# A change to a kernel

A Trainium2 kernel in Tile. Each change is traced through the code before it is run; then its result is given, and at the end why.

## The inputs

From the reference program:

~~~python
D_MODEL = 1024
BATCH = 1
SEQ = 256
DEPTH = 2
HEAD_DIM = 64
DIFF_W = (D_MODEL * 3 // 8)
DELTA_W = (D_MODEL * 3 // 8)
CONV_CH = D_MODEL - DIFF_W - DELTA_W
DIFF_HEADS = DIFF_W // HEAD_DIM
DIFF_DIM = HEAD_DIM // 2
DELTA_HEADS = DELTA_W // HEAD_DIM
CONV_WIDTH = 31
SHORT_CONV = 3
CHUNK = 64
Q_BLOCK = 128
D_FF = 4 * D_MODEL
IN_W = 2 * CONV_CH + 3 * DIFF_W + 4 * DELTA_W + 4 * DELTA_HEADS
NORM_EPS = 1e-6
GRID_W = 64
CTX_LEN = 256
N_MIXERS = 2
N_MLA_LAYERS = (DEPTH + N_MIXERS - 1) // N_MIXERS
N_POOL_LAYERS = DEPTH // N_MIXERS
MLA_HEADS = 8
QK_NOPE_DIM = 128
QK_ROPE_DIM = 64
V_HEAD_DIM = 128
Q_LORA_RANK = 384
KV_LORA_RANK = 256
MLA_IN_DIM = Q_LORA_RANK + KV_LORA_RANK + QK_ROPE_DIM
ROPE_THETA = 10000.0
POOL_WINDOWS = (2, 4, 8, 16)
N_POOL_GROUPS = 4
POOL_GROUP_DIM = D_MODEL // N_POOL_GROUPS
PEER_HEADS = 8
PEER_N_KEYS = 128
PEER_N_EXPERTS = PEER_N_KEYS * PEER_N_KEYS
PEER_QUERY_DIM = 256
PEER_HALF = PEER_QUERY_DIM // 2
PEER_TOPK = 16
def setup_inputs(seed=0):
    out = dict(first_inputs(seed))
    for name, value in second_inputs(seed + 1).items():
        if name != "x":
            out[name + "_2"] = value
    return out
def setup_inputs(seed=0):
    import zlib
    import numpy as np
    out = dict(_drawn_inputs(seed))
    spreads = {}
    factors = {'conv_ln_b': 4.242,
     'ctx_2': 8.0,
     'c_ctx_2': 6.676,
     'b_mod_2': 3.368,
     'mla_w_in_2': 2.962,
     'mla_q_norm_2': 8.0,
     'mla_kv_norm_2': 8.0,
     'mla_w_uq_2': 5.65,
     'mla_w_ukv_2': 2.893,
     'mla_w_o_2': 2.788,
     'pool_scale_2': 5.185}
    for name, (base, spread) in spreads.items():
        noise = np.random.default_rng([zlib.crc32(name.encode()), seed]).standard_normal(out[name].shape)
        drawn = base * np.exp(spread * noise) if base else spread * noise
        out[name] = jnp.asarray(drawn.astype(out[name].dtype))
    for name, factor in factors.items():
        out[name] = (out[name] * factor).astype(out[name].dtype)
    return out
~~~

## The kernel

This version passes the check below. Parts that the changes do not touch are left out, as marked.

~~~python
import math
from contextlib import ExitStack, contextmanager
import numpy as np
import concourse.bass as bass
import concourse.tile as tile
from concourse import mybir
F32 = mybir.dt.float32
FR = mybir.dt.float32r
BF = mybir.dt.bfloat16
I32 = mybir.dt.int32
U32 = mybir.dt.uint32
AF = mybir.ActivationFunctionType
OP = mybir.AluOpType
AX = mybir.AxisListType
PSUM = bass.MemoryType.PSUM
P = 128
NT = 2
D = 1024
KC = 8
SEQ = 256
H6 = 6
EPS = 1e-6
# ... lines 23 to 75 left out
    off, cols = {}, []
# ... lines 77 to 79 left out
        off[k] = (at, at + v.shape[1])
        at += v.shape[1]
        cols.append(v)
    return off, np.concatenate(cols, axis=1)
# ... lines 84 to 102 left out
    parts = [("pre_mix", feat(inp["pre_mix_w"][l])), ("pre_mlp", feat(inp["pre_mlp_w"][l])),
             ("cw", conv_taps(inp["conv_dw_w"][l])),
             ("cb", feat(inp["conv_dw_b"][l])), ("lnw", feat(inp["conv_ln_w"][l])), ("lnb", feat(inp["conv_ln_b"][l])),
             ("subln", np.concatenate([inp["diff_subln_w"][l]] * 2)[:, None]),
             ("dnw", np.concatenate([inp["delta_norm_w"][l]] * 2)[:, None]),
             ("gcw", np.ascontiguousarray(inp["delta_conv_w"][l].reshape(3, 9, P).transpose(2, 1, 0)).reshape(P, 27))]
# ... lines 109 to 132 left out
        lo, hi = np.clip(t - w // 2, 0, SEQ), np.clip(t + w // 2, 0, SEQ)
# ... lines 134 to 192 left out
def body(tc, I, out, taps=None, parts=("b1",)):
    nc = tc.nc
    V, S, G, T, Y = nc.vector, nc.scalar, nc.gpsimd, nc.tensor, nc.sync
    taps = taps or {}
    with ExitStack() as ctx:
        cst = ctx.enter_context(tc.tile_pool(name="cst", bufs=1))
        wst = ctx.enter_context(tc.tile_pool(name="wst", bufs=1))
# ... lines 200 to 202 left out
        def ps(shape, name, tag="mm"):
            if tag == "ab":
                tag = "aabb"[turn[0] % 4]
                turn[0] += 1
            return psp.tile(shape, F32, name=name, tag=tag, bufs=BANKS[tag], padded_shape=[P, 512] if len(shape) == 2 else None)
        def acc4(name):
            return [[ps([P, 512], f"{name}{b}{j}", tag="ab"[b]) for j in range(2)] for b in range(NT)]
        def flat(ap, off, dims):
            return bass.AP(tensor=ap.tensor, offset=ap.offset + off, ap=dims)
        def bcast_row(ap, off, n):
            return flat(ap, off, [[0, P], [1, n]])
# ... lines 214 to 216 left out
            tc.cur_priority = p
            yield
            tc.cur_priority = old
        mcol = cst.tile([P, 2, 48], F32, name="mcol")
# ... lines 221 to 243 stand in the diff
                T.matmul(out_ap, a(k), b(k), start=start and i == 0, stop=stop and i == len(seq) - 1)
        def rstd(pool, ss, n, eps, m, tag, scale=None):
            v = pool.tile([P, m], F32, name="rs_v", tag=tag + "v")
            sh = pool.tile([P, m], I32, name="rs_s", tag=tag + "s")
            yi = pool.tile([P, m], I32, name="rs_y", tag=tag + "y")
            u = pool.tile([P, m], F32, name="rs_u", tag=tag + "u")
            V.tensor_scalar(v, ss, RS_K / n if scale is None else scale, RS_K * eps, op0=OP.mult, op1=OP.add)
            V.tensor_scalar(sh, v.bitcast(I32), 1, None, op0=OP.logical_shift_right)
            V.tensor_scalar(yi, sh, -1.0, float(0x5F1FFFF9 - 2 ** 31), op0=OP.mult, op1=OP.add)
            y = yi.bitcast(F32)
            def sqv():
                if m == 1:
                    V.scalar_tensor_tensor(u, y, v, y, op0=OP.mult, op1=OP.mult)
                else:
                    V.tensor_tensor(u, y, y, OP.mult)
                    V.tensor_tensor(u, u, v, OP.mult)
            sqv()
            V.scalar_tensor_tensor(y, u, -RS_A, y, op0=OP.add, op1=OP.mult)
            sqv()
            V.scalar_tensor_tensor(u, u, -10.0 / 3.0 / RS_B ** 2, u, op0=OP.add, op1=OP.mult)
            V.scalar_tensor_tensor(y, u, 5.0 / RS_B ** 4, y, op0=OP.add, op1=OP.mult)
            return y
# ... lines 266 to 280 left out
        def norm_T(wvec, hT, later=None):
            with ExitStack() as nx:
                pool = later or nx.enter_context(tc.tile_pool(name="nrm", bufs=1))
                hH, hL = hT
                ss = pool.tile([P, NT], F32, name="ss")
                rs = []
                pts = [ps([P, 2, NT, P], "pt", tag="c" if k2 == 3 else "mm") for k2 in range(KC // 2)]
                dg = None if later else pool.tile([P, NT, P], F32, name="dg")
                def power(b):
                    junk = pool.tile([P, D], BF, name="junk", tag="junk", bufs=2)
                    S.activation(junk, xt[:, b, :], AF.Square, accum_out=ss[:, b:b + 1])
                    return rstd(pool, ss[:, b:b + 1], D, EPS, 1, f"nr{b}")
                for b in range(NT):
                    if not later:
                        V.tensor_scalar(dg[:, b, :], ident, power(b), None, op0=OP.mult)
                    for k in range(KC):
                        dst, src = pts[k // 2][:, k % 2, b, :], xt[:, b, k * P:(k + 1) * P]
                        if later:
                            T.transpose(dst, src, ident)
                        else:
                            T.matmul(dst, src, dg[:, b, :], start=True, stop=True)
                for k in range(KC):
                    src = pts[k // 2][:, k % 2].rearrange("p b t -> p (b t)")
                    S.activation(hH[:, k, :], src, AF.Copy, scale=wvec[:, k:k + 1])
                    V.scalar_tensor_tensor(hL[:, k, :], src, wvec[:, k:k + 1], hH[:, k, :].bitcast(F32),
                                           op0=OP.mult, op1=OP.subtract)
                if later:
                    for b in range(NT):
                        r = power(b)
                        r2 = pool.tile([P, 1], F32, name="r2", tag=f"r2{b}")
                        r4 = pool.tile([P, 1], F32, name="r4", tag=f"r4{b}")
                        V.tensor_tensor(r2, r, r, OP.mult)
# ... lines 313 to 320 stand in the diff
                    for k in range(KC):
                        T.transpose(pts[k // 2][:, k % 2, b, :], x[:, b, k * P:(k + 1) * P], ident)
                for k2 in range(KC // 2):
                    h = pool.tile([P, 2, SEQ], F32, name="hm", tag="hm", bufs=2)
                    for kk in range(2):
                        k = 2 * k2 + kk
                        src = pts[k2][:, kk].rearrange("p b t -> p (b t)")
                        S.activation(hH[:, k, :], src, AF.Identity, scale=A[:, k:k + 1], bias=B[:, k:k + 1])
                        V.tensor_scalar(h[:, kk, :], src, A[:, k:k + 1], B[:, k:k + 1], op0=OP.mult, op1=OP.add)
                    ks = slice(2 * k2, 2 * k2 + 2)
                    V.tensor_tensor(hL[:, ks, :], h, hH[:, ks, :].bitcast(F32), OP.subtract)
# ... lines 332 to 338 stand in the diff
                Y.dma_start(vec, I[f"vec{l}"])
                def W(k):
                    a, b = V1[k]
                    return vec[:, a:b]
                rowA = lp.tile([P, 152], F32, name="rowA")
                Y.dma_start(rowA, bcast_row(I[f"row{l}"], 2048, 152))
                yp = tc.alloc_tile_pool(name=f"yp{l}", bufs=1, side="right")
                yT = (yp.tile([P, KC, SEQ], FR, name="yH"), yp.tile([P, KC, SEQ], FR, name="yL"))
                mixer(l, W, rowA, yT)
                with tc.tile_pool(name=f"ro{l}", bufs=1) as rp:
# ... lines 349 to 394 stand in the diff
                for b in bs:
                    for j in range(2):
                        sl = slice(512 * j, 512 * j + 512)
                        ts = slice(P * b, P * b + P)
                        mm3(acc[b][j], lambda k: aT[0][:, k, ts], lambda k: aT[1][:, k, ts],
                            lambda k: wh[:, sl], lambda k: wl[:, sl], [k], k == 0, k == units - 1)
            return acc
        def resid(pool, l, aT, wname, units, pw, extra=None, rs=None):
            prow = pool.tile([P, D], F32, name="prow", tag="prow", bufs=1)
            Y.dma_start(prow, bcast_row(I[f"row{l}"], R1[pw][0], D))
            acc = tok_mm(aT, I[f"{wname}{l}"], units, extra)
            for b in range(NT):
                r2, r4 = rs[b] if rs else (1.0, None)
                ss = pool.tile([P, 2], F32, name="rss", tag="rss", bufs=2)
                t = pool.tile([P, D], F32, name="rt", tag="rt", bufs=2)
                for j in range(2):
                    sl = slice(512 * j, 512 * j + 512)
                    junk = pool.tile([P, 512], BF, name="rjunk", tag="rjunk", bufs=2)
                    S.activation(junk, acc[b][j], AF.Square, accum_out=ss[:, j:j + 1])
                    V.scalar_tensor_tensor(t[:, sl], acc[b][j], r2, prow[:, sl], op0=OP.mult, op1=OP.mult)
                s2 = pool.tile([P, 1], F32, name="rs2", tag="rs2", bufs=2)
                V.tensor_tensor(s2, ss[:, 0:1], ss[:, 1:2], OP.add)
                r = rstd(pool, s2, D, EPS, 1, f"rr{b}", scale=r4)
                for j in range(2):
                    sl = slice(512 * j, 512 * j + 512)
                    V.scalar_tensor_tensor(xt[:, b, sl], t[:, sl], r, xt[:, b, sl], op0=OP.mult, op1=OP.add)
        def mixer(l, W, rowA, yT):
            mp = tc.alloc_tile_pool(name=f"mp{l}", bufs=1)
            ac = tc.alloc_tile_pool(name=f"ac{l}", bufs=1, side="right")
            hp = tc.alloc_tile_pool(name=f"hp{l}", bufs=1, side="right")
            hH, hL = hp.tile([P, KC, SEQ], FR, name="hH"), hp.tile([P, KC, SEQ], FR, name="hL")
            norm_T(W("pre_mix"), (hH, hL))
            gp = tc.alloc_tile_pool(name=f"gp{l}", bufs=1, side="right")
# ... lines 428 to 505 left out
            sc = tc.alloc_tile_pool(name=f"sc{l}", bufs=1, side="right")
            mid["yv"] = sp.tile([P, 2, 24, 64], F32, name="yv")
            mid["wT"] = sp.tile([P, 2, 3, SEQ], F32, name="wT")
            with tc.tile_pool(name=f"sv{l}", bufs=1) as sv:
# ... lines 510 to 588 left out
                        sc = ps([P, SEQ], "sc", tag="b")
# ... lines 590 to 607 left out
                    aT = pool.tile([P, 2, P], F32, name="aT", tag="aT", bufs=2)
# ... lines 609 to 770 left out
            B = sc.tile([P, 2, 8, 3, 64], F32, name="B")
# ... lines 772 to 917 left out
        def mod_start(pool, i):
            n = 2 if i == 0 else 1
            rows = pool.tile([P, n, D], F32, name="crow")
            Y.dma_start(rows.rearrange("p a d -> p (a d)"), flat(I["cc"], 0, [[0, P], [1, n * D]]))
            S.activation(rows, rows, AF.Silu)
            return rows
        def mod_unit(pool, rows, i, n):
            w = pool.tile([P, D], F32, name="mdw", tag="mdw", bufs=3)
            Y.dma_start(w, flat(I[f"w_mod{i}"], n * P * D, [[D, P], [1, D]]))
            for who in range(2 if i == 0 and n < 16 else 1):
                junk = pool.tile([P, D], BF, name="mdj", tag="mdj", bufs=1)
                dst = mctx[:, n:n + 1] if who else mcol[:, i, n:n + 1]
                V.tensor_tensor_reduce(junk, w, rows[:, who, :], 1.0, 0.0, OP.mult, OP.add, dst)
        def mod_end(pool, i):
# ... lines 932 to 939 stand in the diff
            T.transpose(pt[:48, :], mcol[:, i, :], ident)
            mr = pool.tile([48, P], F32, name="mdr", tag="mdr", bufs=1)
            S.copy(mr, pt[:48, :])
            Y.dma_start(dm, mr)
        def mod_AB(pool, i, j, ln=None, ctx_=False):
            m = mctx if ctx_ else mcol[:, i, :]
            sh, sc = m[:, 24 * j:24 * j + 8], m[:, 24 * j + 8:24 * j + 16]
            A = pool.tile([P, 8], F32, name="mA", tag=f"mA{int(ctx_)}")
            if ln is None:
                V.tensor_scalar(A, sc, 1.0, None, op0=OP.add)
                return A, sh
            B = pool.tile([P, 8], F32, name="mB", tag="mB")
            c = 32 * ln[0] + 16 * ln[1]
            V.scalar_tensor_tensor(A, sc, 1.0, lnf[:, c:c + 8], op0=OP.add, op1=OP.mult)
            V.scalar_tensor_tensor(B, sc, 1.0, lnf[:, c + 8:c + 16], op0=OP.add, op1=OP.mult)
            V.tensor_tensor(B, B, sh, OP.add)
            return A, B
        def post_norm(pool, acc, i, j, nxt=None):
# ... lines 958 to 963 left out
            if nxt:
                A, B = mod_AB(pool, nxt[0], nxt[1], (i, j))
            xn = pool.tile([P, NT, D], F32, name="xn")
            for b in range(NT):
                st = pool.tile([P, 2, 6], F32, name="pst", tag="pst", bufs=2)
                mv = pool.tile([P, 2], F32, name="pmv", tag="pmv", bufs=2)
                for q in range(2):
                    sl = slice(512 * q, 512 * q + 512)
                    t = pool.tile([P, 512], F32, name="pnt", tag="pnt", bufs=2)
                    V.tensor_tensor(t, acc[b][q], gate[:, sl], OP.mult)
                    V.scalar_tensor_tensor(xt[:, b, sl], xt[:, b, sl], 4.0 ** 0.25, t, op0=OP.mult, op1=OP.add)
                    V.bn_stats(st[:, q, :], xt[:, b, sl])
                V.bn_aggr(mv, st)
                r = rstd(pool, mv[:, 1:2], 1.0, 1e-5, 1, f"pn{b}")
                V.tensor_scalar(xn[:, b, :], xt[:, b, :], mv[:, 0:1], r, op0=OP.subtract, op1=OP.mult)
            if nxt:
                mod_T(xn, A, B, nxt[2])
# ... lines 981 to 987 stand in the diff
                Y.dma_start(g5, I["mla_g"])
                rope = mp.tile([P, NT, 2, 32], F32, name="rope")
# ... lines 990 to 996 stand in the diff
                    cos = rope[:, b, 0, None, :].to_broadcast([P, nh, 32])
                    sin = rope[:, b, 1, None, :].to_broadcast([P, nh, 32])
                    t1 = pool.tile([P, 8, 32], F32, name="rt1", tag="rt1", bufs=2)[:, :nh]
                    t2 = pool.tile([P, 8, 32], F32, name="rt2", tag="rt2", bufs=2)[:, :nh]
                    V.tensor_tensor(t1, x1, cos, OP.mult)
                    V.tensor_tensor(t2, x2, sin, OP.mult)
                    V.tensor_tensor(dst[:, :, 0:32], t1, t2, OP.subtract)
# ... lines 1004 to 1018 stand in the diff
                            ts = slice(P * b, P * b + P)
                            for j, sl in ((0, slice(0, 384)), (1, slice(384, 704))):
# ... lines 1021 to 1074 stand in the diff
                        wh = wh[:, :n].rearrange("p (k c) -> p k c", k=3)
                        wl = wl[:, :n].rearrange("p (k c) -> p k c", k=3)
                        for b in range(NT):
                            ts = slice(P * b, P * b + P)
# ... lines 1079 to 1085 stand in the diff
                        wl = wl[:, :n].rearrange("p (k c) -> p k c", k=3)
                        pt = ps([P, 2, SEQ], "pqn")
                        for i in range(2):
# ... lines 1089 to 1130 stand in the diff
                            pe = ap_.tile([P, 512], F32, name="mpe", tag="mpe", bufs=2)
                            z = ap_.tile([P, 1], F32, name="mz", tag="mz", bufs=3)
                            S.activation(pe, sc, AF.Exp, scale=scale, bias=nm, accum_out=z)
                            V.reciprocal(z, z)
                            V.tensor_scalar(pe, pe, z, None, op0=OP.mult)
                            pt = ps([P, 4, P], "ppT")
                            for kb in range(4):
                                T.transpose(pt[:, kb, :], pe[:, P * kb:P * kb + P], ident)
                            S.copy(pT[:, :, ts], pt)
# ... lines 1140 to 1147 stand in the diff
        def pool_mix(ip, hxT, hT):
            with ExitStack() as mx:
                mp = mx.enter_context(tc.tile_pool(name="pm", bufs=1))
                psc = mp.tile([P, 8], F32, name="psc")
                Y.dma_start(psc, I["pool_scale"])
                bands = mp.tile([P, 4, NT, SEQ], F32, name="bands")
                Y.dma_start(bands.rearrange("p g b t -> p (g b t)"), I["bands"])
                zt = mp.tile([P, NT, D], F32, name="zt")
                acc = tok_mm(hxT, I["pool_w_in"], 8)
                ip.release()
                for b in range(NT):
                    for j in range(2):
                        (S.copy if j else V.tensor_copy)(zt[:, b, 512 * j:512 * j + 512], acc[b][j])
                pT = [mp.tile([P, 8, SEQ], FR, name=f"plT{n}") for n in "HL"]
                yT = [mp.tile([P, 8, SEQ], FR, name=f"pyT{n}") for n in "HL"]
# ... lines 1163 to 1169 left out
                for g in range(4):
                    wh, wl = wunit(I["pool_w_grp"], g * P * n, n)
# ... lines 1172 to 1183 left out
                with tc.tile_pool(name="pmo", bufs=1) as op_:
                    post_norm(op_, acc, 1, 0, (1, 1, hT))
        UH = 14
        def peer(i, up, hT, nxt):
# ... lines 1188 to 1194 left out
            tk = tc.alloc_tile_pool(name=f"tk{i}", bufs=1, side="right")
# ... lines 1196 to 1262 left out
                sq = tk.tile([P, 2, P], F32, name="fsq", tag="fsq", bufs=1)
# ... lines 1264 to 1291 left out
            with tc.tile_pool(name=f"gp{i}", bufs=1, side="right") as gp:
# ... lines 1293 to 1323 left out
            with tc.tile_pool(name=f"vp{i}", bufs=1, side="right") as vp:
# ... lines 1325 to 1328 left out
                for e2, bs in [(e, (0, 1)) for e in range(P - 2)] + [(e, (b,)) for b in range(NT) for e in (P - 2, P - 1)]:
                    if e2 not in ws:
                        raw = wst.tile([P, WMAX], F32, name="wraw", tag="wraw", bufs=4)
# ... lines 1332 to 1335 left out
                        if e2 % 2 == 0:
                            wH = vp.tile([P, 2, SEQ], FR, name="wH", tag="wH", bufs=2)
                            wL = vp.tile([P, 2, SEQ], FR, name="wL", tag="wL", bufs=2)
                            src = Sg[:, e2:e2 + 2, :]
                            S.copy(wH, src)
                            V.tensor_tensor(wL, src, wH.bitcast(F32), OP.subtract)
                    vh, vl = ws[e2]
                    for b in bs:
                        ts = slice(P * b, P * b + P)
                        for j in range(2):
                            sl = slice(512 * j, 512 * j + 512)
                            mm3(acc[b][j], lambda k: wH[:, e2 % 2, ts], lambda k: wL[:, e2 % 2, ts],
                                lambda k: vh[:, sl], lambda k: vl[:, sl], [0], e2 == 0, e2 == P - 1)
                if rows is not None:
                    mod_end(vp, 1)
            sgp.release()
            pp.release()
            if nxt is not None:
# ... lines 1354 to 1370 stand in the diff
                return (1, 0, hx["t"])
            peer(0, up, hT, mk)
            tap("xb0", xt)
            if "peer1" in parts:
                hx["p"].release()
                hx["u"].release()
                return
            pool_mix(hx["p"], hx["t"], hx["h"])
            tap("xa1", xt)
            peer(1, hx["u"], hx["h"], None)
        if "b1" in parts:
            b1p = tc.alloc_tile_pool(name="b1p", bufs=1)
            cs = b1p.tile([P, C_ARR.shape[1] - P], F32, name="cs")
            Y.dma_start(cs, I["consts"][:, P:])
            def C(k):
                a, b = C_OFF[k]
                return cs[:, a - P:b - P]
            oh16 = b1p.tile([P, 16, P], FR, name="oh16")
            G.dma_start(oh16.rearrange("p m c -> p (m c)"), I["oh16"])
            ndist = b1p.tile([P, NT, SEQ], BF, name="ndist")
# ... lines 1391 to 1397 stand in the diff
        Y.dma_start(out.rearrange("(b p) d -> p b d", p=P), xt)
def kernel(**inputs):
    import concourse.bacc as _bacc
    from concourse.bass_utils import run_bass_kernel_spmd as _run
# ... lines 1402 to 1407 left out
    out = nc.dram_tensor("out_0", (SEQ, D), F32, kind="ExternalOutput").ap()
    with tile.TileContext(nc, schedule_with_timeline_sim=True) as tc:
        body(tc, aps, out, parts=("b1", "b2"))
    r = _run(nc, [arrays], core_ids=[0])
    return r.results[0]["out_0"].reshape(1, SEQ, D)
~~~

## The check

Each version is built for the chip and then run in the instruction-level simulator with its race detector on. The run must end, and the outputs must be finite and agree with the reference within bounds. A version can fail by a data race, a semaphore race, a deadlock, NaN or inf, wrong values, a read of memory that it has not written, or a refusal by the build. The simulator fills memory that was never written with NaN and refuses most reads of bytes that still belong to an earlier tile. Tile gives a tile its slot at its first write; tiles of one tag take their slots in the order in which the code first writes them, while other ready work may be reordered; a deadlock over slots is found when the kernel is built.

## Change 1, to the kernel above

~~~diff
--- before.py
+++ after.py
@@ -221,23 +221,25 @@
         mctx = cst.tile([P, 16], F32, name="mctx")
         lnf = cst.tile([P, 64], F32, name="lnf")
         Y.dma_start(lnf, I["lnf"])
+        bcol0 = cst.tile([P, 16], F32, name="bcol0")
+        Y.dma_start(bcol0, I["b_mod"][:, 0:16])
         ident = cst.tile([P, P], F32, name="ident")
         Y.dma_start(ident, I["consts"][:, 0:P])
         xt = cst.tile([P, NT, D], F32, name="xt")
         Y.dma_start(xt, I["x"].rearrange("(b p) d -> p b d", p=P))
         WMAX = 4 * TOK_W
-        def load_w(ap, off, n, name="wraw"):
+        def load_w(ap, off, n, stride=None):
             raw = wst.tile([P, WMAX], F32, name="wraw", tag="wraw", bufs=4)
-            Y.dma_start(raw[:, :n], flat(ap, off, [[n, P], [1, n]]))
+            Y.dma_start(raw[:, :n], flat(ap, off, [[stride or n, P], [1, n]]))
             return raw
-        def split_w(raw, n):
-            h = wst.tile([P, WMAX], FR, name="wh", tag="wh", bufs=3)
-            lo = wst.tile([P, WMAX], FR, name="wl", tag="wl", bufs=2)
+        def split_w(raw, n, pool=None, bufs=0):
+            h = (pool or wst).tile([P, WMAX], FR, name="wh", tag="wh", bufs=bufs if pool else 3)
+            lo = (pool or wst).tile([P, WMAX], FR, name="wl", tag="wl", bufs=bufs if pool else 2)
             S.copy(h[:, :n], raw[:, :n])
             V.tensor_tensor(lo[:, :n], raw[:, :n], h[:, :n].bitcast(F32), OP.subtract)
             return h, lo
-        def wunit(ap, off, n):
-            return split_w(load_w(ap, off, n), n)
+        def wunit(ap, off, n, pool=None, bufs=0):
+            return split_w(load_w(ap, off, n), n, pool, bufs)
         def mm3(out_ap, lh, ll, rh, rl, ks, start, stop):
             seq = [(lh, rh, k) for k in ks] + [(lh, rl, k) for k in ks] + [(ll, rh, k) for k in ks]
             for i, (a, b, k) in enumerate(seq):
@@ -313,8 +315,9 @@
                         V.scalar_tensor_tensor(r4, r2, RS_K / D, r2, op0=OP.mult, op1=OP.mult)
                         rs.append((r2, r4))
                 return rs
-        def mod_T(x, A, B, hT):
-            with tc.tile_pool(name="mdt", bufs=1) as pool:
+        def mod_T(x, A, B, hT, pool=None):
+            with ExitStack() as mx:
+                pool = pool or mx.enter_context(tc.tile_pool(name="mdt", bufs=1))
                 hH, hL = hT
                 pts = [ps([P, 2, NT, P], "pt", tag="c" if k2 == 3 else "mm") for k2 in range(KC // 2)]
                 for b in range(NT):
@@ -332,7 +335,7 @@
         def tap(name, src):
             if name in taps:
                 Y.dma_start(taps[name], src)
-        def block1(l):
+        def block1(l, early=None):
             with ExitStack() as lx:
                 lp = lx.enter_context(tc.tile_pool(name=f"lp{l}", bufs=1))
                 vec = lp.tile([P, I[f"vec{l}"].shape[1]], F32, name="vec")
@@ -349,46 +352,53 @@
                     resid(rp, l, yT, "w_out", KC, "post_mix")
                 yp.release()
                 tap(f"xm{l}", xt)
-                with ExitStack() as mx:
-                    fp = mx.enter_context(tc.tile_pool(name=f"fp{l}", bufs=1))
-                    hT = (fp.tile([P, KC, SEQ], FR, name="hH"), fp.tile([P, KC, SEQ], FR, name="hL"))
-                    rs = norm_T(W("pre_mlp"), hT, fp)
-                    gH = fp.tile([P, 32, SEQ], FR, name="gH")
-                    gL = fp.tile([P, 32, SEQ], FR, name="gL")
-                    n = KC * P
-                    rows = mod_start(fp, 0) if "b2" in parts else None
-                    todo = list(range(16)) if l == 0 else list(range(16, 48))
-                    def extra():
-                        if rows is not None and todo:
-                            mod_unit(fp, rows, 0, todo.pop(0))
-                    for u in range(16):
-                        if l == 1 or u % 2:
-                            extra()
-                        pt = ps([P, 2, SEQ], "pf")
-                        for i in range(2):
-                            wh, wl = wunit(I[f"ff1{l}"], (2 * u + i) * P * n, n)
-                            wh = wh[:, :n].rearrange("p (k c) -> p k c", k=KC)
-                            wl = wl[:, :n].rearrange("p (k c) -> p k c", k=KC)
-                            mm3(pt[:, i, :], lambda k: wh[:, k, :], lambda k: wl[:, k, :],
-                                lambda k: hT[0][:, k, :], lambda k: hT[1][:, k, :], range(KC), True, True)
-                        r = fp.tile([P, 2, SEQ], F32, name="fr", tag="fr", bufs=2)
-                        sq = fp.tile([P, 2, SEQ], F32, name="fsq", tag="fsq", bufs=2)
-                        S.activation(r, pt, AF.Relu)
-                        G.tensor_tensor(sq, r, r, OP.mult)
-                        S.copy(gH[:, 2 * u:2 * u + 2, :], sq)
-                        V.tensor_tensor(gL[:, 2 * u:2 * u + 2, :], sq, gH[:, 2 * u:2 * u + 2, :].bitcast(F32), OP.subtract)
-                    resid(fp, l, (gH, gL), "ff2", 32, "post_mlp",
-                          lambda k: extra() if k % (2 if l else 4) == 1 else None, rs)
-                    if l == 1 and rows is not None:
-                        mod_end(fp, 0)
+                fp = tc.alloc_tile_pool(name=f"fp{l}", bufs=1)
+                fh = tc.alloc_tile_pool(name=f"fh{l}", bufs=1, side="right")
+                hT = (fh.tile([P, KC, SEQ], FR, name="hH"), fh.tile([P, KC, SEQ], FR, name="hL"))
+                rs = norm_T(W("pre_mlp"), hT, fp)
+                gH = fp.tile([P, 32, SEQ], FR, name="gH")
+                gL = fp.tile([P, 32, SEQ], FR, name="gL")
+                n = KC * P
+                rows = mod_start(fp, 0) if "b2" in parts else None
+                todo = list(range(16)) if l == 0 else list(range(16, 48))
+                def extra():
+                    if rows is not None and todo:
+                        mod_unit(fp, rows, 0, todo.pop(0))
+                for u in range(16):
+                    if l == 1 or u % 2:
+                        extra()
+                    pt = ps([P, 2, SEQ], "pf")
+                    for i in range(2):
+                        wh, wl = wunit(I[f"ff1{l}"], (2 * u + i) * P * n, n)
+                        wh = wh[:, :n].rearrange("p (k c) -> p k c", k=KC)
+                        wl = wl[:, :n].rearrange("p (k c) -> p k c", k=KC)
+                        mm3(pt[:, i, :], lambda k: wh[:, k, :], lambda k: wl[:, k, :],
+                            lambda k: hT[0][:, k, :], lambda k: hT[1][:, k, :], range(KC), True, True)
+                    r = fp.tile([P, 2, SEQ], F32, name="fr", tag="fr", bufs=2)
+                    sq = fp.tile([P, 2, SEQ], F32, name="fsq", tag="fsq", bufs=2)
+                    S.activation(r, pt, AF.Relu)
+                    G.tensor_tensor(sq, r, r, OP.mult)
+                    S.copy(gH[:, 2 * u:2 * u + 2, :], sq)
+                    V.tensor_tensor(gL[:, 2 * u:2 * u + 2, :], sq, gH[:, 2 * u:2 * u + 2, :].bitcast(F32), OP.subtract)
+                fh.release()
+                def during(k):
+                    if k % (2 if l else 4) == 1:
+                        extra()
+                    if k == 16 and early:
+                        early()
+                resid(fp, l, (gH, gL), "ff2", 32, "post_mlp", during, rs)
+                if l == 1 and rows is not None:
+                    mod_end(fp, 0)
+                fp.release()
                 tap(f"x{l}", xt)
-        def tok_mm(aT, wap, units, extra=None):
+        def tok_mm(aT, wap, units, extra=None, deep=2, pool=None):
             acc = acc4("acc")
-            order = [(k, (0, 1)) for k in range(units - 2)] + [(k, (b,)) for b in range(NT) for k in (units - 2, units - 1)]
+            order = [(k, (0, 1)) for k in range(units - deep)]
+            order += [(k, (b,)) for b in range(NT) for k in range(units - deep, units)]
             ws = {}
             for k, bs in order:
                 if k not in ws:
-                    ws[k] = wunit(wap, k * P * D, D)
+                    ws[k] = wunit(wap, k * P * D, D, pool if units - deep <= k < units - 2 else None, deep - 2)
                     if extra:
                         extra(k)
                 wh, wl = ws[k]
@@ -932,8 +942,6 @@
             bcol = pool.tile([P, 48], F32, name="bcol")
             Y.dma_start(bcol, I["b_mod"][:, 48 * i:48 * i + 48])
             V.tensor_tensor(mcol[:, i, :], mcol[:, i, :], bcol, OP.add)
-            if i == 0:
-                V.tensor_tensor(mctx, mctx, bcol[:, 0:16], OP.add)
             dm = tc.dram_tile([48, P], F32, name=f"mods{i}")
             mods[i] = dm
             pt = ps([P, P], "pmc")
@@ -981,7 +989,7 @@
             for b in range(NT):
                 V.tensor_tensor(xt[:, b, :], xn[:, b, :], lng, OP.mult)
                 (G if nxt else V).tensor_tensor(xt[:, b, :], xt[:, b, :], lnb, OP.add)
-        def mla(hT):
+        def mla(hT, hcT):
             with ExitStack() as mx:
                 mp = mx.enter_context(tc.tile_pool(name="mla", bufs=1))
                 g5 = mp.tile([P, 5], F32, name="g5")
@@ -990,7 +998,9 @@
                 Y.dma_start(rope.rearrange("p b a c -> p (b a c)"), I["rope"])
                 cqT = [mp.tile([P, 3, SEQ], FR, name=f"cqT{n}") for n in "HL"]
                 ckT = [mp.tile([P, 2, 2 * SEQ], FR, name=f"ckT{n}") for n in "HL"]
-                krT = mp.tile([P, 2 * SEQ], F32, name="krT")
+                krT = [mp.tile([P, 2 * SEQ], FR, name=f"krT{n}") for n in "HL"]
+                knT = [mp.tile([P, 8, 2 * SEQ], FR, name=f"knT{n}") for n in "HL"]
+                vt = mp.tile([P, 4, D], F32, name="vt")
                 oT = [mp.tile([P, 8, SEQ], FR, name=f"oT{n}") for n in "HL"]
                 def rot(pool, dst, src, b, nh):
                     x1, x2 = src[:, :, 0:32], src[:, :, 32:64]
@@ -1004,15 +1014,77 @@
                     V.tensor_tensor(t1, x1, sin, OP.mult)
                     V.tensor_tensor(t2, x2, cos, OP.mult)
                     V.tensor_tensor(dst[:, :, 32:64], t1, t2, OP.add)
+                def both(dst, src, scale=None):
+                    if scale is None:
+                        S.copy(dst[0], src)
+                        V.tensor_tensor(dst[1], src, dst[0].bitcast(F32), OP.subtract)
+                    else:
+                        S.activation(dst[0], src, AF.Copy, scale=scale)
+                        V.scalar_tensor_tensor(dst[1], src, scale, dst[0].bitcast(F32), op0=OP.mult, op1=OP.subtract)
+                def kv_side(pool, zs, part, tag):
+                    ck = pool.tile([P, NT, 256], F32, name="ck", tag=f"ck{part}")
+                    kr = pool.tile([P, NT, 2, 64], F32, name="kr", tag=f"kr{part}")
+                    ss = pool.tile([P, NT], F32, name="kss", tag=f"kss{part}")
+                    for b in range(NT):
+                        junk = pool.tile([P, 256], BF, name="kjunk", tag="kjunk", bufs=2)
+                        S.activation(junk, zs[b][:, :256], AF.Square, accum_out=ss[:, b:b + 1])
+                    r = rstd(pool, ss, 256.0, EPS, NT, f"mk{part}")
+                    for b in range(NT):
+                        V.tensor_scalar(ck[:, b, :], zs[b][:, :256], r[:, b:b + 1], None, op0=OP.mult)
+                        if part:
+                            S.copy(kr[:, b, 0, :], zs[b][:, 256:320])
+                        else:
+                            kr0 = pool.tile([P, 1, 64], F32, name="kr0", tag="krx", bufs=2)
+                            S.copy(kr0[:, 0, :], zs[b][:, 256:320])
+                            rot(pool, kr[:, b, 0:1, :], kr0, b, 1)
+                        S.copy(kr[:, b, 1, :], kr[:, b, 0, :])
+                    cs_ = slice(SEQ * part, SEQ * part + SEQ)
+                    for c in range(2):
+                        pt = ps([P, NT, P], "pck", tag=tag)
+                        for b in range(NT):
+                            T.transpose(pt[:, b, :], ck[:, b, P * c:P * c + P], ident)
+                        both([t[:, c, cs_] for t in ckT], pt.rearrange("p b t -> p (b t)"), g5[:, 3 + c:4 + c])
+                    pt = ps([P, NT, P], "pkr", tag=tag)
+                    for b in range(NT):
+                        T.transpose(pt[:, b, :], kr[:, b].rearrange("p a c -> p (a c)"), ident)
+                    both([t[:, cs_] for t in krT], pt.rearrange("p b t -> p (b t)"))
+                def kv_up(part, tag):
+                    n = 2 * 512
+                    cs_ = slice(SEQ * part, SEQ * part + SEQ)
+                    for u in range(2):
+                        wh, wl = wunit(I["mla_w_uk"], u * P * n, n)
+                        wh = wh[:, :n].rearrange("p (k c) -> p k c", k=2)
+                        wl = wl[:, :n].rearrange("p (k c) -> p k c", k=2)
+                        for i in range(2):
+                            pt = ps([P, 2, SEQ], "pkn", tag=tag)
+                            for e in range(2):
+                                sl = slice(P * (2 * i + e), P * (2 * i + e) + P)
+                                mm3(pt[:, e, :], lambda k: wh[:, k, sl], lambda k: wl[:, k, sl],
+                                    lambda k: ckT[0][:, k, cs_], lambda k: ckT[1][:, k, cs_], range(2), True, True)
+                            h = 4 * u + 2 * i
+                            both([t[:, h:h + 2, cs_] for t in knT], pt)
+                    for u in range(2):
+                        wh, wl = wunit(I["mla_w_uv"], u * P * n, n)
+                        wh = wh[:, :n].rearrange("p (k c) -> p k c", k=2)
+                        wl = wl[:, :n].rearrange("p (k c) -> p k c", k=2)
+                        for b in range(NT):
+                            ts = slice(SEQ * part + P * b, SEQ * part + P * b + P)
+                            pt = ps([P, 512], "pvt", tag=tag)
+                            mm3(pt, lambda k: ckT[0][:, k, ts], lambda k: ckT[1][:, k, ts],
+                                lambda k: wh[:, k, :], lambda k: wl[:, k, :], range(2), True, True)
+                            (S.copy if b else V.tensor_copy)(vt[:, 2 * part + b, 512 * u:512 * u + 512], pt)
                 with tc.tile_pool(name="mla_in", bufs=1) as ip:
+                    zc = [ps([P, 512], f"zc{b}") for b in range(NT)]
+                    for k in range(KC):
+                        wh, wl = split_w(load_w(I["mla_w_in"], k * P * 704 + 384, 320, 704), 320)
+                        for b in range(NT):
+                            ts = slice(P * b, P * b + P)
+                            mm3(zc[b][:, :320], lambda k: hcT[0][:, k, ts], lambda k: hcT[1][:, k, ts],
+                                lambda k: wh[:, :320], lambda k: wl[:, :320], [k], k == 0, k == KC - 1)
                     hxT = [ip.tile([P, KC, SEQ], FR, name=f"hx{n}") for n in "HL"]
-                    hcT = [ip.tile([P, KC, SEQ], FR, name=f"hc{n}") for n in "HL"]
-                    ctx_t = ip.tile([P, NT, D], F32, name="ctx_t")
-                    Y.dma_start(ctx_t, I["ctx"].rearrange("(b p) d -> p b d", p=P))
-                    mod_T(ctx_t, *mod_AB(ip, 0, 0, ctx_=True), hcT)
                     mod_T(xt, *mod_AB(ip, 0, 0), hxT)
+                    kv_side(ip, zc, 1, "c")
                     acc = acc4("z")
-                    accc = [ps([P, 512], f"zc{b}") for b in range(NT)]
                     for k in range(KC):
                         wh, wl = wunit(I["mla_w_in"], k * P * 704, 704)
                         for b in range(NT):
@@ -1021,54 +1093,25 @@
                                 w = sl.stop - sl.start
                                 mm3(acc[b][j][:, :w], lambda k: hxT[0][:, k, ts], lambda k: hxT[1][:, k, ts],
                                     lambda k: wh[:, sl], lambda k: wl[:, sl], [k], k == 0, k == KC - 1)
-                            mm3(accc[b][:, :320], lambda k: hcT[0][:, k, ts], lambda k: hcT[1][:, k, ts],
-                                lambda k: wh[:, 384:704], lambda k: wl[:, 384:704], [k], k == 0, k == KC - 1)
+                    kv_up(1, "mm")
                     cq = ip.tile([P, NT, 384], F32, name="cq")
-                    ck = ip.tile([P, 4, 256], F32, name="ck")
-                    kr = ip.tile([P, 4, 2, 64], F32, name="kr")
-                    kr0 = ip.tile([P, 2, 64], F32, name="kr0")
-                    ss = ip.tile([P, 6], F32, name="mss")
+                    ss = ip.tile([P, NT], F32, name="mss")
                     junk = ip.tile([P, 384], BF, name="mjunk")
                     for b in range(NT):
                         S.activation(junk, acc[b][0][:, :384], AF.Square, accum_out=ss[:, b:b + 1])
-                        S.activation(junk[:, :256], acc[b][1][:, :256], AF.Square, accum_out=ss[:, 2 + b:3 + b])
-                        S.activation(junk[:, :256], accc[b][:, :256], AF.Square, accum_out=ss[:, 4 + b:5 + b])
-                    r1 = rstd(ip, ss[:, 0:2], 384.0, EPS, 2, "m1")
-                    r2 = rstd(ip, ss[:, 2:6], 256.0, EPS, 4, "m2")
+                    r1 = rstd(ip, ss, 384.0, EPS, NT, "m1")
                     for b in range(NT):
                         V.tensor_scalar(cq[:, b, :], acc[b][0][:, :384], r1[:, b:b + 1], None, op0=OP.mult)
-                        V.tensor_scalar(ck[:, b, :], acc[b][1][:, :256], r2[:, b:b + 1], None, op0=OP.mult)
-                        V.tensor_scalar(ck[:, 2 + b, :], accc[b][:, :256], r2[:, 2 + b:3 + b], None, op0=OP.mult)
-                        S.copy(kr0[:, b, :], acc[b][1][:, 256:320])
-                        rot(ip, kr[:, b, 0:1, :], kr0[:, b:b + 1, :], b, 1)
-                        S.copy(kr[:, 2 + b, 0, :], accc[b][:, 256:320])
-                    V.tensor_copy(kr[:, :, 1, :], kr[:, :, 0, :])
                     for c in range(3):
-                        pt = ps([P, NT, P], "pcq")
+                        pt = ps([P, NT, P], "pcq", tag="c")
                         for b in range(NT):
                             T.transpose(pt[:, b, :], cq[:, b, P * c:P * c + P], ident)
-                        src = pt.rearrange("p b t -> p (b t)")
-                        S.activation(cqT[0][:, c, :], src, AF.Copy, scale=g5[:, c:c + 1])
-                        V.scalar_tensor_tensor(cqT[1][:, c, :], src, g5[:, c:c + 1], cqT[0][:, c, :].bitcast(F32),
-                                               op0=OP.mult, op1=OP.subtract)
-                    for c in range(2):
-                        pt = ps([P, 4, P], "pck")
-                        for b in range(4):
-                            T.transpose(pt[:, b, :], ck[:, b, P * c:P * c + P], ident)
-                        src = pt.rearrange("p b t -> p (b t)")
-                        S.activation(ckT[0][:, c, :], src, AF.Copy, scale=g5[:, 3 + c:4 + c])
-                        V.scalar_tensor_tensor(ckT[1][:, c, :], src, g5[:, 3 + c:4 + c], ckT[0][:, c, :].bitcast(F32),
-                                               op0=OP.mult, op1=OP.subtract)
-                    pt = ps([P, 4, P], "pkr")
-                    for b in range(4):
-                        T.transpose(pt[:, b, :], kr[:, b].rearrange("p a c -> p (a c)"), ident)
-                    S.copy(krT, pt.rearrange("p b t -> p (b t)"))
+                        both([t[:, c, :] for t in cqT], pt.rearrange("p b t -> p (b t)"), g5[:, c:c + 1])
+                    kv_side(ip, [acc[b][1] for b in range(NT)], 0, "ab")
                 with tc.tile_pool(name="mla_at", bufs=1) as ap_:
-                    qnT = ap_.tile([P, 8, SEQ], F32, name="qnT")
-                    qr = ap_.tile([P, NT, 8, 64], F32, name="qr")
-                    qrT = ap_.tile([P, 4, SEQ], F32, name="qrT")
-                    knT = ap_.tile([P, 8, 2 * SEQ], F32, name="knT")
-                    vt = ap_.tile([P, 4, D], F32, name="vt")
+                    qnT = [ap_.tile([P, 8, SEQ], FR, name=f"qnT{n}") for n in "HL"]
+                    qs = ap_.tile([P, NT, 8, 2, 64], FR, name="qs")
+                    qrT = ap_.tile([P, 8, SEQ], FR, name="qrT")
                     n = 3 * 256
                     for u in range(2):
                         wh, wl = wunit(I["mla_w_uqr"], u * P * n, n)
@@ -1079,7 +1122,9 @@
                             pt = ps([P, 256], "pqr")
                             mm3(pt, lambda k: cqT[0][:, k, ts], lambda k: cqT[1][:, k, ts],
                                 lambda k: wh[:, k, :], lambda k: wl[:, k, :], range(3), True, True)
-                            rot(ap_, qr[:, b, 4 * u:4 * u + 4, :], pt.rearrange("p (h c) -> p h c", h=4), b, 4)
+                            qr = ap_.tile([P, 4, 64], F32, name="qr", tag="qr", bufs=2)
+                            rot(ap_, qr, pt.rearrange("p (h c) -> p h c", h=4), b, 4)
+                            both([qs[:, b, 4 * u:4 * u + 4, a, :] for a in range(2)], qr)
                     for u in range(4):
                         wh, wl = wunit(I["mla_w_uqn"], u * P * n, n)
                         wh = wh[:, :n].rearrange("p (k c) -> p k c", k=3)
@@ -1089,42 +1134,25 @@
                             sl = slice(P * i, P * i + P)
                             mm3(pt[:, i, :], lambda k: wh[:, k, sl], lambda k: wl[:, k, sl],
                                 lambda k: cqT[0][:, k, :], lambda k: cqT[1][:, k, :], range(3), True, True)
-                        S.copy(qnT[:, 2 * u:2 * u + 2, :], pt)
+                        both([t[:, 2 * u:2 * u + 2, :] for t in qnT], pt)
                     for c in range(4):
-                        pt = ps([P, NT, P], "pqrT")
-                        for b in range(NT):
-                            T.transpose(pt[:, b, :], qr[:, b, 2 * c:2 * c + 2, :].rearrange("p h e -> p (h e)"), ident)
-                        S.copy(qrT[:, c, :], pt.rearrange("p b t -> p (b t)"))
-                    n = 2 * 512
-                    for u in range(2):
-                        wh, wl = wunit(I["mla_w_uk"], u * P * n, n)
-                        wh = wh[:, :n].rearrange("p (k c) -> p k c", k=2)
-                        wl = wl[:, :n].rearrange("p (k c) -> p k c", k=2)
-                        for i in range(4):
-                            sl = slice(P * i, P * i + P)
-                            pt = ps([P, 2 * SEQ], "pkn")
-                            mm3(pt, lambda k: wh[:, k, sl], lambda k: wl[:, k, sl],
-                                lambda k: ckT[0][:, k, :], lambda k: ckT[1][:, k, :], range(2), True, True)
-                            S.copy(knT[:, 4 * u + i, :], pt)
-                    for u in range(2):
-                        wh, wl = wunit(I["mla_w_uv"], u * P * n, n)
-                        wh = wh[:, :n].rearrange("p (k c) -> p k c", k=2)
-                        wl = wl[:, :n].rearrange("p (k c) -> p k c", k=2)
-                        for b in range(4):
-                            ts = slice(P * b, P * b + P)
-                            pt = ps([P, 512], "pvt")
-                            mm3(pt, lambda k: ckT[0][:, k, ts], lambda k: ckT[1][:, k, ts],
-                                lambda k: wh[:, k, :], lambda k: wl[:, k, :], range(2), True, True)
-                            V.tensor_copy(vt[:, b, 512 * u:512 * u + 512], pt)
+                        pt = ps([P, 2, NT, P], "pqrT")
+                        for e in range(2):
+                            for b in range(NT):
+                                T.transpose(pt[:, e, b, :], qs[:, b, 2 * c + e].bitcast(F32).rearrange("p a e -> p (a e)"), ident)
+                        S.copy(qrT[:, 2 * c:2 * c + 2, :], pt.rearrange("p e b t -> p e (b t)"))
+                    kv_up(0, "mm")
                     scale = 192 ** -0.5
                     for h in range(8):
                         pT = ap_.tile([P, 4, SEQ], F32, name="pT", tag="pT", bufs=2)
-                        r0 = 64 * (h % 2)
                         for b in range(NT):
                             ts = slice(P * b, P * b + P)
                             sc = ps([P, 512], "msc", tag="ab")
-                            T.matmul(sc, qnT[:, h, ts], knT[:, h, :], start=True, stop=False)
-                            T.matmul(sc, qrT[r0:r0 + 64, h // 2, ts], krT[r0:r0 + 64, :], start=False, stop=True)
+                            T.matmul(sc, qnT[0][:, h, ts], knT[0][:, h, :], start=True, stop=False)
+                            T.matmul(sc, qnT[0][:, h, ts], knT[1][:, h, :], start=False, stop=False)
+                            T.matmul(sc, qnT[1][:, h, ts], knT[0][:, h, :], start=False, stop=False)
+                            T.matmul(sc, qrT[:, h, ts], krT[0], start=False, stop=False)
+                            T.matmul(sc, qrT[0:64, h, ts], krT[1][0:64, :], start=False, stop=True)
                             nm = ap_.tile([P, 1], F32, name="mnm", tag="mnm", bufs=3)
                             V.tensor_reduce(nm, sc, axis=AX.X, op=OP.max, negate=True)
                             V.tensor_scalar(nm, nm, scale, None, op0=OP.mult)
@@ -1140,8 +1168,7 @@
                         po = ps([P, SEQ], "pmo")
                         for kb in range(4):
                             T.matmul(po, vt[:, kb, P * h:P * h + P], pT[:, kb, :], start=kb == 0, stop=kb == 3)
-                        S.copy(oT[0][:, h, :], po)
-                        V.tensor_tensor(oT[1][:, h, :], po, oT[0][:, h, :].bitcast(F32), OP.subtract)
+                        both([t[:, h, :] for t in oT], po)
                 with tc.tile_pool(name="mla_o", bufs=1) as op_:
                     acc = tok_mm(oT, I["mla_w_o"], 8)
                     post_norm(op_, acc, 0, 0, (0, 1, hT))
@@ -1354,17 +1381,26 @@
                 nxt = nxt()
             with tc.tile_pool(name=f"po{i}", bufs=1) as op_:
                 post_norm(op_, acc, i, 1, nxt)
+        hx = {}
+        def hpool(name):
+            p = tc.alloc_tile_pool(name=name, bufs=1, side="right")
+            return p, [p.tile([P, KC, SEQ], FR, name=f"{name}{n}") for n in "HL"]
+        def early_ctx():
+            hx["u0"] = up = tc.alloc_tile_pool(name="up0", bufs=1, side="right")
+            hx["hc"] = [up.tile([P, KC, SEQ], FR, name=f"hc{n}", tag=f"up{n}") for n in "HL"]
+            V.tensor_tensor(mctx, mctx, bcol0, OP.add)
+            with tc.tile_pool(name="ctxp", bufs=1, side="right") as cp:
+                ctx_t = cp.tile([P, NT, D], F32, name="ctx_t")
+                Y.dma_start(ctx_t, I["ctx"].rearrange("(b p) d -> p b d", p=P))
+                mod_T(ctx_t, *mod_AB(cp, 0, 0, ctx_=True), hx["hc"], cp)
         def block2():
-            def hpool(name):
-                p = tc.alloc_tile_pool(name=name, bufs=1, side="right")
-                return p, [p.tile([P, KC, SEQ], FR, name=f"{name}{n}") for n in "HL"]
-            up, hT = hpool("up0")
-            mla(hT)
+            up = hx["u0"]
+            hT = [up.tile([P, KC, SEQ], FR, name=f"up0{n}", tag=f"up{n}") for n in "HL"]
+            mla(hT, hx["hc"])
             tap("xa0", xt)
             if "nopeer" in parts:
                 up.release()
                 return
-            hx = {}
             def mk():
                 hx["u"], hx["h"] = hpool("up1")
                 hx["p"], hx["t"] = hpool("pmx")
@@ -1391,7 +1427,7 @@
             G.dma_start(ndist.rearrange("p b c -> p (b c)"), I["ndist"])
             block1(0)
             if "b1one" not in parts:
-                block1(1)
+                block1(1, early_ctx if "b2" in parts else None)
             b1p.release()
         if "b2" in parts:
             block2()
~~~

### Trace

1. The hunks in order.
   - Constants: `bcol0` [P,16] is loaded from `b_mod`. `load_w` gains a stride; `split_w`/`wunit` gain pool and bufs.
   - `mod_T`: optional pool.
   - `block1`: `fp` becomes an explicit left pool, `hT` moves to right pool `fh`, and `early` runs at k == 16.
   - `tok_mm`: `deep=2`, `pool=None`.
   - `mod_end`: the `mctx` bias add is removed.
   - `mla`: context projection first into `zc` (tag mm), then `kv_side`, `kv_up`; `krT`, `knT`, `qnT` become high/low pairs; `qs` and `qrT` are repacked.
   - Tail: `early_ctx`, with `up0` opened early and shared through tags upH/upL.

2. Is `mctx` complete when `early_ctx` reads it? Block 0 has `todo = range(16)`. Odd u in 0..15 gives 8 calls. `k % 4 == 1` for k = 1, 5, ..., 29 gives 8 more, so columns 0..15 are all written before block 1. Block 1 handles n = 16..47, where `n < 16` is false, so `mctx` is not touched. `bcol0` holds columns 0:16 of `b_mod`, the same bytes as the removed `bcol[:, 0:16]` for i = 0. The add occurs once, before `mod_AB(cp, 0, 0, ctx_=True)`.

3. Does `early` fire exactly once? `tok_mm` with units 32 walks k = 0..29, then 30, 31 per b. `extra(k)` is called only on the first meeting of k, so k = 16 occurs once. Block 0 gets `early=None`. `hx` is bound in `body` before `block1(1)` is called.

4. Default `deep=2`: the pool condition is `units - 2 <= k < units - 2`, never true, so the pool is None and the buffer counts remain 3 and 2. The order is the old one.

5. Pool nesting. Right side: `yp` released, `fh` opened and released, `up0` opened, `ctxp` opened and closed; `up0` stays at the bottom. Left side: `lp`, then `fp`; `fp.release()` precedes the exit of `lp`. `b1p` is left and unaffected by `up0`. `hc` and `up0H/L` share one slot per tag. `hc` is last read by the `zc` matmuls; the new `hT` is first written in the `mod_T` of `post_norm`, after the projection that needs them, so the slot frees without a cycle.

6. PSUM in `early_ctx`: `acc4` holds two banks of a and two of b. `mod_T` asks for three mm and one c, and the resid loop holds none of these. The full request matches the one made by `norm_T`. It fits.

7. PSUM in `mla`. `zc` takes two mm tiles, then `mod_T(xt, ...)` needs three mm tiles and one c. With three mm banks (the count that `pts` implies, since 2+2+3+1 = 8), pts[0] takes the last one. Its transposes for b = 0, k = 0, 1 go; k = 2 must wait for a bank of tag mm to come free, from `zc` or from `pts[0]` itself. Is that a cycle? The readers of `zc` are the Square activations, the `tensor_scalar` into `ck`, and `S.copy(kr[:, b, 0, :], ...)`. None takes data from `mod_T`, and none needs a PSUM slot. The first PSUM tile of `kv_side` is `pck` with tag c, written after those reads. These reads are ready work that may be placed ahead of the blocked transposes. ACT is strict FIFO per the Trainium skill's PSUM page, yet a `mod_T` activation on pts[0] is not ready before both b halves are transposed, so it need not sit ahead of the Squares.

8. A remaining piece of step 7: `ck`, `kr` and the statistics tiles are created in `ip` after the inner pool `mdt` has closed. If their bytes were the `hm` bytes of `mdt`, the `zc` readers would wait on `mod_T`. How `ip` is placed relative to `mdt` is not printed. The printed lines do not show such an overlap, so this stays a risk, not a finding.

9. `zc` operand: `load_w(..., k * P * 704 + 384, 320, 704)` reads row stride 704, columns 384..703. The last element is 7·90112+384+127·704+319 = 720895, the final element of 1024·704. Width 320 is 256 latent plus 64 rope columns, as `kv_side` slices.

10. `kv_side(…, 0, "ab")`: acc holds all a and b banks. The `cq` reads of `acc[b][0]` and the `ck`, `kr0` reads of `acc[b][1]` all precede the first `pck` transpose, so slots free. Part 0 fills columns 0:256 and part 1 fills 256:512, the old key order.

11. `kv_up`: u = 0, i = 0 writes heads 0, 1; u = 1, i = 1 writes heads 6, 7. `pt` [P,2,SEQ] is 2048 bytes, one bank. Each half finishes its group before the next start, so the cleared bits (the Trainium skill, PSUM) harm nothing. `vt` rows are 2·part+b, b = 0, 1, so all four rows are written before use. Each `both` has one PSUM tensor input and SBUF outputs of 4 bytes.

12. Rope score. `qs[..., 0, :]` is high and `qs[..., 1, :]` is low; transposed, partitions 0..63 are high and 64..127 low. `kr` holds the key twice, so `qrT · krT[0]` is (qH+qL)·kH, and the 64-row matmul adds qH·kL. With the three nope products this is the split product, without the tiny low-low term. Both operands are FR in every score matmul, and the group starts once and stops once. The `pqrT` tile [P,2,2,128] is a full bank and reads out in e, b, t order, matching `qrT[:, 2c:2c+2, :]`. `pT` and `vt` remain F32 together.

13. Space. In block 1, `fp` loses 16 KiB of `hT`, while `up0` adds 16 KiB and `ctxp` about 12 KiB (`ctx_t` 8, `hm` 4). The total depends on `cs` and `TOK_W`, which are left out. In attention: `mla` is about 82.5 KiB, `mla_at` about 50, `up0` 16, `cst` 9.25; `wst` is nine WMAX tiles, 36 KiB at width 1024. That is near 195 KiB under about 208; the true WMAX is not printed.

14. Weighing. Values, ranks, order and operands all close. The riskiest new access is `pts[1]` of `mod_T` waiting on an mm bank while `zc` holds two; the independent `zc` reads in `kv_side` close it. Space is the second risk. The forecast is a pass, with a build-time deadlock as the main alternative.

Verdict before the run: it passes the check (chance of passing: 66 in 100).

### Result

The version passed the check.

## Why change 1 passed

A near version read memory that it had not written, or went out of bounds:

~~~text
RuntimeError: Attempt to read data for sbuf tensor mctx_65 (id: 7) accessed memory that's partially uninitialized
~~~

From that version to this one:

~~~diff
--- before.py
+++ after.py
@@ -382,6 +382,4 @@
                     V.tensor_tensor(gL[:, 2 * u:2 * u + 2, :], sq, gH[:, 2 * u:2 * u + 2, :].bitcast(F32), OP.subtract)
                 fh.release()
-                if l == 0 and rows is not None:
-                    V.tensor_tensor(mctx, mctx, bcol0, OP.add)
                 def during(k):
                     if k % (2 if l else 4) == 1:
@@ -1391,4 +1389,5 @@
             hx["u0"] = up = tc.alloc_tile_pool(name="up0", bufs=1, side="right")
             hx["hc"] = [up.tile([P, KC, SEQ], FR, name=f"hc{n}", tag=f"up{n}") for n in "HL"]
+            V.tensor_tensor(mctx, mctx, bcol0, OP.add)
             with tc.tile_pool(name="ctxp", bufs=1, side="right") as cp:
                 ctx_t = cp.tile([P, NT, D], F32, name="ctx_t")
~~~

The closest place is the bias add, which moved away from `mod_end`. `V.tensor_tensor(mctx, mctx, bcol0, OP.add)` reads all 16 columns of `mctx`. Each column is written by `mod_unit` alone, as the output of a `tensor_tensor_reduce` with `who` = 1.

In block 0, the `u` loop calls `extra()` at the eight odd values of `u`, filling columns 0 to 7. Columns 8 to 15 come from `during` at k = 1, 5, ..., 29, inside `resid`.

The near version made the add in block 0 after `fh.release()` and before `resid`. Eight columns then had no writer before the read. The message names `mctx_65` as partially uninitialized, and the moved add is the only `mctx` line that differs.

In the passing version the add stands in `early_ctx`, called at k = 16 of block 1. All 16 units precede it, and block 1 handles n = 16 to 47, which never touch `mctx`. The kernel before the change added after all units, in `mod_end`.

The deciding rule is the simulator's: a vector instruction such as this add may not read memory never written. It comes from the check's text and the message. Tile orders a read after earlier writes, and here these did not yet exist.

The trace in hindsight. The forecast was right, and step 2 decided it: eight calls from odd `u`, eight from `k % 4 == 1`, all before the add in `early_ctx`. Its counts hold. Step 14 nevertheless named the `zc` bank wait as the riskiest access, not this add.

Step 11 is false as worded: "Each `both` has one PSUM tensor input". The call that fills `qs` reads `qr`, an SBUF tile, so it has none; the operands stay legal.

Step 7 rests on a guessed bank count, since `BANKS` is left out. Step 8 rests on unseen pool placement, and step 13 on the unprinted `WMAX` and `cs` sizes. The pass settles both doubts for the build and the simulator: no deadlock over slots and enough space. No chip run is shown.

To carry over. When an add over a whole tile moves away from the end of staggered column writers, count which columns have been written at the new place, across every loop and callback that fills them.
